# A change to a kernel

A Trainium2 kernel in Tile. Each change is traced through the code before it is run; then its result is given, and at the end why.

## The inputs

From the reference program:

~~~python
D_MODEL = 1024
BATCH = 1
SEQ = 1024
DEPTH = 2
MIX_WIDTH = D_MODEL
ATTN_WIDTH = MIX_WIDTH // 2
POOL_WIDTH = MIX_WIDTH - ATTN_WIDTH
HEAD_DIM = 64
N_HEADS = ATTN_WIDTH // HEAD_DIM
N_KV_HEADS = 2
GROUP = N_HEADS // N_KV_HEADS
KV_WIDTH = N_KV_HEADS * HEAD_DIM
WINDOW = 128
BLOCK = 128
ROT_DIM = HEAD_DIM // 4
ROPE_THETA = 500000.0
POOL_WINDOWS = (2, 4, 8, 16)
N_POOL_GROUPS = len(POOL_WINDOWS)
POOL_GROUP_WIDTH = POOL_WIDTH // N_POOL_GROUPS
IN_WIDTH = ATTN_WIDTH + 2 * KV_WIDTH + POOL_WIDTH
D_FF = ((int(np.ceil(8 * D_MODEL / 3)) + 255) // 256) * 256
N_MOD = 6
EPS = 1e-6
NEG_INF = -1e30
kernel_name = "hybrid_swa_sink_pool_swiglu_block"
_drawn_inputs = setup_inputs
def setup_inputs(seed: int = 0) -> dict:
    key = jax.random.key(seed)
    ks = jax.random.split(key, 20)
    f32 = jnp.float32
    def nrm(k, shape, scale):
        return jax.random.normal(k, shape, f32) * scale
    x = jax.random.normal(ks[0], (BATCH, SEQ, D_MODEL), f32)
    c = jax.random.normal(ks[1], (BATCH, D_MODEL), f32)
    offsets = jax.random.randint(ks[2], (BATCH, 1), 0, 4096, dtype=jnp.int32)
    positions = (offsets + jnp.arange(SEQ, dtype=jnp.int32)[None, :]).astype(jnp.int32)
    return {
        "x": x,
        "c": c,
        "positions": positions,
        "ada_w": nrm(ks[3], (DEPTH, D_MODEL, N_MOD * D_MODEL), D_MODEL ** -0.5),
        "ada_b": nrm(ks[4], (DEPTH, N_MOD * D_MODEL), 0.02),
        "w_in": nrm(ks[5], (DEPTH, D_MODEL, IN_WIDTH), D_MODEL ** -0.5),
        "b_in": nrm(ks[6], (DEPTH, IN_WIDTH), 0.02),
        "sinks": nrm(ks[7], (DEPTH, N_HEADS), 1.0),
        "pool_w": nrm(ks[8], (DEPTH, N_POOL_GROUPS, POOL_GROUP_WIDTH, POOL_GROUP_WIDTH), POOL_GROUP_WIDTH ** -0.5),
        "pool_scale": 1.0 + nrm(ks[9], (DEPTH, POOL_WIDTH), 0.1),
        "w_out": nrm(ks[10], (DEPTH, MIX_WIDTH, D_MODEL), MIX_WIDTH ** -0.5),
        "w_gate": nrm(ks[11], (DEPTH, D_MODEL, D_FF), D_MODEL ** -0.5),
        "w_up": nrm(ks[12], (DEPTH, D_MODEL, D_FF), D_MODEL ** -0.5),
        "w_down": nrm(ks[13], (DEPTH, D_FF, D_MODEL), D_FF ** -0.5),
        "g_pre_mix": 1.0 + nrm(ks[14], (DEPTH, D_MODEL), 0.02),
        "g_post_mix": 1.0 + nrm(ks[15], (DEPTH, D_MODEL), 0.02),
        "g_pre_ffn": 1.0 + nrm(ks[16], (DEPTH, D_MODEL), 0.02),
        "g_post_ffn": 1.0 + nrm(ks[17], (DEPTH, D_MODEL), 0.02),
    }
def setup_inputs(seed=0):
    import zlib
    import numpy as np
    out = dict(_drawn_inputs(seed))
    spreads = {}
    factors = {'b_in': 4.744,
     'sinks': 8.0,
     'g_pre_mix': 4.015,
     'g_post_mix': 3.755,
     'g_pre_ffn': 3.639,
     'g_post_ffn': 4.664}
    for name, (base, spread) in spreads.items():
        noise = np.random.default_rng([zlib.crc32(name.encode()), seed]).standard_normal(out[name].shape)
        drawn = base * np.exp(spread * noise) if base else spread * noise
        out[name] = __import__('jax').numpy.asarray(drawn.astype(out[name].dtype))
    for name, factor in factors.items():
        out[name] = (out[name] * factor).astype(out[name].dtype)
    return out
~~~

## The kernel

This version passes the check below. Parts that the changes do not touch are left out, as marked.

~~~python
import math
from contextlib import ExitStack
import numpy as np
import concourse.bass as bass
import concourse.tile as tile
from concourse import mybir
from concourse.masks import make_identity
from concourse._compat import with_exitstack
F32 = mybir.dt.float32
F32R = mybir.dt.float32r
BF16 = mybir.dt.bfloat16
I32 = mybir.dt.int32
AF = mybir.ActivationFunctionType
ALU = mybir.AluOpType
PSUM = bass.MemoryType.PSUM
DRAM = bass.MemoryType.DRAM
P = 128
S = 1024
D = 1024
DEPTH = 2
NH = 8
NKV = 2
GRP = NH // NKV
HD = 64
ATT = NH * HD
KVW = NKV * HD
QK = ATT + KVW
QKV = ATT + 2 * KVW
POOLW = D - ATT
INW = QKV + POOLW
DFF = 2816
NFF = DFF // P
NPAIR = NFF // 2
KD = D // P
T = 512
NT = T // P
NHALF = S // T
WINDOWS = (2, 4, 8, 16)
HALO = 16
EPS = 1e-6
THETA = 500000.0
ROT = HD // 4
RH = ROT // 2
NEG = -1e30
SCALE = HD ** -0.5
RSQRT_MAGIC = 1597463007.0
ROUND_MAGIC = 12582912.0
def two_pi_parts():
    parts, rest = [], 2.0 * math.pi
    for _ in range(6):
        step = 2.0 ** (math.floor(math.log2(rest)) - 5)
        part = math.floor(rest / step) * step
        parts.append(part)
        rest -= part
    parts.append(float(np.float32(rest)))
    return parts
# ... lines 57 to 79 left out
):
    nc = tc.nc
    const = ctx.enter_context(tc.tile_pool(name="const", bufs=1))
    sb = ctx.enter_context(tc.tile_pool(name="sb", bufs=1))
    ps = ctx.enter_context(tc.tile_pool(name="ps", bufs=1, space=PSUM))
    dr = ctx.enter_context(tc.tile_pool(name="dr", bufs=1, space=DRAM))
    SHARED = dict(
        hT=8, fn=4, raw=2, hi=3, lo=3, sa=2, sb=2, ar=2, ada=1, ph=3,
        junk=1, st=12, rs=8, ss=4, halo=8, G=1, rows=1, cols=2, colp=4, sk=2,
    )
    REGIONS = dict(
        mix=dict(cfa=2, cfb=2, qkv=6, bqkv=1, uT=4, pt=2, vz=5, rt=1, qT=1, pth=2, pwh=1, pwl=1),
        up=dict(t2=8, t1=8, t3=8, b22=8, t4=8),
        down=dict(one_b21=1, two_b21=5, one_b12=1, two_b12=5, one_b22=1, two_b22=5, bh=5, bl=2),
    )
    now = {}
    def region(name):
        if "pool" in now:
            now.pop("pool").release()
        if name:
            now.update(name=name, pool=tc.alloc_tile_pool(name=name, bufs=1, reuse_waits="tile"))
    def t_(tag, shape, dt=F32):
        if tag in SHARED:
            return sb.tile(shape, dt, tag=tag, name=tag, bufs=SHARED[tag])
        return now["pool"].tile(shape, dt, tag=tag, name=tag, bufs=REGIONS[now["name"]][tag])
    WIDE = dict(raw=2048, hi=1024, lo=1024)
    def part(tag, n=512):
        tile_, used = now.get(tag, (None, WIDE[tag]))
        if used + n > WIDE[tag]:
            tile_, used = t_(tag, [P, WIDE[tag]], F32 if tag == "raw" else F32R), 0
        now[tag] = (tile_, used + n)
        return tile_[:, used : used + n]
    region("mix")
    def acc_bank():
        return ps.tile([P, 512], F32, tag="acc", name="acc", bufs=4)
    def msc_bank():
        return ps.tile([P, 512], F32, tag="msc", name="msc", bufs=3)
    eye = t_("G", [P, D])[:, :P]
    make_identity(nc, eye)
    ident_r = const.tile([P, P], F32R, name="ident")
# ... lines 120 to 123 left out
    ones_r = const.tile([P, 1], F32R, name="ones_r")
# ... lines 125 to 129 left out
    picks = const.tile([P, 7], F32R, name="picks")
    nc.vector.tensor_copy(picks, pick_row)
    mask = const.tile([P, 2, 2 * P], F32, name="mask")
# ... lines 133 to 144 left out
    tpos = const.tile([P, HALO], I32, name="tpos")
    nc.gpsimd.iota(tpos, pattern=[[1, HALO]], base=1, channel_multiplier=0)
    rcnt = const.tile([P, len(WINDOWS), HALO], F32, name="rcnt")
# ... lines 148 to 150 left out
    c_raw = const.tile([P, KD], F32, name="c_raw")
    nc.sync.dma_start(c_raw, c[0].rearrange("(p j) -> p j", j=KD))
    c_act = const.tile([P, KD], F32, name="c_act")
    nc.scalar.activation(c_act, c_raw, AF.Silu)
    NB = S // P
    pos_i = const.tile([P, NB], I32, name="pos_i")
    nc.gpsimd.dma_start(pos_i, positions[0].rearrange("(t p) -> p t", p=P))
    cos_t = const.tile([P, NB, RH], F32, name="cos_t")
    sin_t = const.tile([P, NB, RH], F32, name="sin_t")
    ang = t_("pt", [P, NB, RH])
    turns = t_("pt", [P, NB, RH])
    pos_f = const.tile([P, NB], F32, name="pos_f")
    inv_freq = (THETA ** (-np.arange(0, ROT, 2) / ROT)).astype(np.float32)
    def rotary_tables(prev):
        after(nc.vector.tensor_copy(pos_f, pos_i), prev)
        for i in range(RH):
            nc.vector.tensor_scalar(ang[:, :, i], pos_f, float(inv_freq[i]), None, op0=ALU.mult)
        nc.vector.tensor_scalar(turns, ang, 1.0 / (2.0 * math.pi), None, op0=ALU.mult)
        nc.vector.tensor_scalar(turns, turns, ROUND_MAGIC, None, op0=ALU.add)
        nc.vector.tensor_scalar(turns, turns, ROUND_MAGIC, None, op0=ALU.subtract)
        for part in two_pi_parts():
            nc.vector.scalar_tensor_tensor(ang, turns, -part, ang, op0=ALU.mult, op1=ALU.add)
        nc.vector.tensor_scalar(ang, ang, math.pi, -math.pi, op0=ALU.min, op1=ALU.max)
        nc.scalar.activation(sin_t, ang, AF.Sin)
        nc.vector.scalar_tensor_tensor(cos_t, ang, -1.0, ang, op0=ALU.mult, op1=ALU.max)
        nc.vector.tensor_scalar(cos_t, cos_t, -1.0, math.pi / 2.0, op0=ALU.mult, op1=ALU.add)
        nc.scalar.activation(cos_t, cos_t, AF.Sin)
    def split(hi, lo, src):
        nc.scalar.activation(hi, src, AF.Copy)
        nc.vector.tensor_sub(lo, src, hi.bitcast(F32))
    def weight(*srcs):
        raw = part("raw")
        for psl, view, src in srcs:
            dst = raw[psl]
            if view:
                dst = dst.rearrange("p (a b) -> p a b", a=view)
            nc.sync.dma_start(dst, src)
        hi, lo = part("hi"), part("lo")
        split(hi, lo, raw)
        return hi, lo
    def after(ins, prev):
        tc.add_manual_dep(
            ins.ins, prev.ins.name,
            mybir.DependencyInfo(mybir.DependencyClass.NoSync, mybir.DependencyReason.DATA),
            reason="order on the same engine",
        )
    ALLP = slice(0, P)
    tiles = [slice(t * P, (t + 1) * P) for t in range(NT)]
    def mm3(dst, lh, ll, rh, rl, first, last, prev=None):
        ins = nc.tensor.matmul(dst, lh, rh, start=first, stop=False)
        if prev is not None:
            after(ins, prev)
        nc.tensor.matmul(dst, lh, rl, start=False, stop=False)
        return nc.tensor.matmul(dst, ll, rh, start=False, stop=last)
    def rsqrt_mean(ss, n):
        a = t_("rs", [P, 8])[:, :n]
        y = t_("rs", [P, 8])[:, :n]
        z = t_("rs", [P, 8])[:, :n]
        nc.vector.tensor_scalar(a, ss, 1.0 / D, EPS, op0=ALU.mult, op1=ALU.add)
        nc.vector.tensor_scalar(
            y.bitcast(I32), a.bitcast(I32), -0.5, RSQRT_MAGIC, op0=ALU.mult, op1=ALU.add
        )
        for _ in range(3):
            nc.vector.scalar_tensor_tensor(z, y, -0.5, a, op0=ALU.mult, op1=ALU.mult)
            nc.vector.tensor_mul(z, z, y)
            nc.vector.scalar_tensor_tensor(y, z, 1.5, y, op0=ALU.add, op1=ALU.mult)
        return y
    def ada_sum(l, n0, got):
        src = ada_w[l].rearrange("(p j) n -> p j n", j=KD)
        acc, ws = None, []
        for j in range(0, KD + 2, 2):
            for i, w in enumerate(ws, j - 2):
                if i == 0:
                    acc = t_("ada", [P, 512])
                    nc.vector.tensor_scalar(acc, w, c_act[:, 0:1], None, op0=ALU.mult)
                else:
                    nc.vector.scalar_tensor_tensor(
                        acc, w, c_act[:, i : i + 1], acc, op0=ALU.mult, op1=ALU.add
                    )
            ws = []
            if j < KD:
                for i in (j, j + 1):
                    w = t_("ar", [P, 512])
                    nc.sync.dma_start(w, src[:, i, n0 : n0 + 512])
                    ws.append(w)
                yield
        got += [t_("ph", [P, 512], F32R), t_("ph", [P, 512], F32R)]
        split(*got, acc)
        yield
    NROW = 6 * KD + 2 * KD + 4 + 4
    def load_cols(l):
        rows = t_("rows", [P, P])[:NROW]
        r = 0
        for src, n in (
            (ada_b[l], 6 * KD), (g_pre_mix[l], KD), (g_pre_ffn[l], KD),
            (pool_scale[l], 4), (b_in[l, QKV:INW], 4),
        ):
            (nc.sync if l else nc.scalar).dma_start(rows[r : r + n, :], src.rearrange("(r p) -> r p", p=P))
            r += n
        bank = msc_bank()
        nc.tensor.transpose(bank[:, :NROW], rows, ident[:NROW, :NROW])
        cols = t_("cols", [P, NROW])
        nc.vector.tensor_copy(cols, bank[:, :NROW])
        return cols
    CW = 2 * P
    def ada_first_load(n0):
        src = ada_w[0].rearrange("(p j) n -> p j n", j=KD)
        tags = {0: ("cfa",) * 2, 1: ("cfb",) * 2, 2: ("sa", "sa", "sb", "sb"), 3: ("cfa",) * 2}[n0 // CW]
        nj = KD // len(tags)
        ws = []
        for i, tag in enumerate(tags):
            w = t_(tag, [P, nj, 2, CW])
            for m, part in enumerate((1, 0)):
                c0 = part * D + n0
                nc.sync.dma_start(w[:, :, m, :], src[:, i * nj : (i + 1) * nj, c0 : c0 + CW])
            ws += [w[:, j].rearrange("p m n -> p (m n)") for j in range(nj)]
        return ws
    def ada_first_sum(ws):
        acc = t_("ar", [P, 512])
        last = nc.vector.tensor_scalar(acc, ws[0], c_act[:, 0:1], None, op0=ALU.mult)
        for j in range(1, KD):
            last = nc.vector.scalar_tensor_tensor(acc, ws[j], c_act[:, j : j + 1], acc, op0=ALU.mult, op1=ALU.add)
        return acc, last
    def ada_first_row(ws):
        bank = msc_bank()
        for j in range(KD):
            nc.tensor.matmul(bank[0:1, :], c_act[:, j : j + 1], ws[j], start=j == 0, stop=j == KD - 1)
        row = t_("ar", [P, 512])[0:1]
        nc.scalar.activation(row, bank[0:1, :], AF.Copy)
        return row
    def ada_first_ab(n0, acc, cols, ab):
        bank = msc_bank()
        for i in range(4):
            nc.tensor.matmul(
                bank[:, i : i + 1], acc[:, i * P : (i + 1) * P], ones[: acc.shape[0], 0:1], start=True, stop=True
            )
        o = slice(n0 // P, n0 // P + 2)
        for m, part in enumerate((1, 0)):
            k0 = part * KD + n0 // P
            nc.vector.tensor_add(ab[:, m, o], bank[:, 2 * m : 2 * m + 2], cols[:, k0 : k0 + 2])
        ada_scale(ab, 0, o, cols)
    def ada_scale(ab, sub, o, cols):
        g0 = 6 * KD + sub * KD
        nc.vector.scalar_tensor_tensor(
            ab[:, 0, o], ab[:, 0, o], 1.0, cols[:, g0 + o.start : g0 + o.stop], op0=ALU.add, op1=ALU.mult
        )
    def ada_pair(l, sub, cols, ab):
        held = {}
        def close(r, hi, lo):
            if r == 0:
                held["bank"] = msc_bank()
            dst, pick = held["bank"][0:4, :], picks[:, 3 - r : 7 - r]
            nc.tensor.matmul(dst, pick, hi, start=r == 0, stop=False)
            nc.tensor.matmul(dst, pick, lo, start=False, stop=r == 3)
            if r < 3:
                return
            rows = t_("ar", [P, 512])[0:4]
            nc.scalar.activation(rows, dst, AF.Copy)
            bank = msc_bank()
            for i in range(4):
                nc.tensor.transpose(bank[:, 4 * i : 4 * i + 4], rows[:, i * P : (i + 1) * P], ident[0:4, 0:4])
            tv = bank[:, 0:16].rearrange("p (i m o) -> p m o i", i=4, m=2)
            for m in range(2):
                k0 = (3 * sub + 1 - m) * KD
                nc.vector.tensor_add(
                    ab[:, m, :].rearrange("p (o i) -> p o i", o=2), tv[:, m],
                    cols[:, k0 : k0 + KD].rearrange("p (o i) -> p o i", o=2),
                )
            ada_scale(ab, sub, slice(0, KD), cols)
        return [
            (l, (3 * sub + 1 - r // 2) * D + r % 2 * 512, lambda hi, lo, r=r: close(r, hi, lo))
# ... lines 322 to 324 left out
    def ada_gate(l, sub):
        gates[l, sub] = row = dr.tile([1, D], F32, tag="gate", name="gate", bufs=2 * DEPTH)
        def close(half, hi, lo):
            n0 = (3 * sub + 2) * D + half * 512
            o = slice(half * 512, half * 512 + 512)
            gb = t_("ar", [P, 512])[0:1]
            gg = t_("ar", [P, 512])[0:1]
            nc.sync.dma_start(gb, ada_b[l : l + 1, n0 : n0 + 512])
            nc.sync.dma_start(gg, (g_post_ffn if sub else g_post_mix)[l : l + 1, o])
            bank = msc_bank()
            nc.tensor.matmul(bank[0:1, :], picks[:, 3:4], hi, start=True, stop=False)
# ... lines 336 to 340 left out
            (l, (3 * sub + 2) * D + half * 512, lambda hi, lo, half=half: close(half, hi, lo))
            for half in range(2)
        ]
    def load_gate(l, sub):
        G = t_("G", [P, D])
        nc.sync.dma_start(G, gates[l, sub].to_broadcast([P, D]))
        return G
    ADA = KD // 2 + 1
    def ada_stream(jobs):
        for l, n0, close in jobs:
            got = []
            yield from ada_sum(l, n0, got)
            close(*got)
    spill, normed = {}, {}
    for h in range(NHALF):
        spill[h] = x[0, h * T : (h + 1) * T, :]
    def square_sum(ss, t, i, src):
        junk = t_("junk", [P, 512], BF16)
        nc.scalar.activation(
            junk, src, AF.Square, accum_out=ss[:, 2 * t + i : 2 * t + i + 1]
        )
    def inv_rms(ss):
        n = ss.shape[1] // 2
        sm = t_("rs", [P, 8])
        nc.vector.tensor_reduce(
            sm[:, :n], ss.rearrange("p (t i) -> p t i", i=2), axis=mybir.AxisListType.X, op=ALU.add
        )
        return rsqrt_mean(sm[:, :n], n)
    def stats(xs):
        ss = t_("rs", [P, 8])
        for t in range(NT):
            for i in range(2):
                square_sum(ss, t, i, xs[t][:, i * 512 : (i + 1) * 512])
        return inv_rms(ss)
    def normalise(h, xs, rstd, keep=False):
        dst = None if keep else dr.tile([T, D], F32, tag=f"n{h}", name=f"n{h}", bufs=2)
        for t in range(NT):
            if t % 2 == 0:
                last = nc.vector.tensor_scalar(xs[t], xs[t], rstd[:, t : t + 1], None, op0=ALU.mult)
            else:
                nc.scalar.activation(xs[t], xs[t], AF.Copy, scale=rstd[:, t : t + 1])
            if not keep:
                nc.sync.dma_start(dst[t * P : (t + 1) * P, :], xs[t])
        normed[h] = dst
        return last
    def pre_norm_raw(h, k, ab, prev=None, xs=None, hf=None):
        if xs is None:
            xk = part("raw").rearrange("p (t n) -> p t n", t=NT)
            nc.sync.dma_start(
                xk, normed[h].rearrange("(t p) n -> p t n", p=P)[:, :, k * P : (k + 1) * P]
            )
            src = [xk[:, t, :] for t in range(NT)]
        else:
            src = [xt[:, k * P : (k + 1) * P] for xt in xs]
        bank = msc_bank()
        for t in range(NT):
            ins = nc.tensor.transpose(bank[:, t * P : (t + 1) * P], src[t], ident)
            if prev is not None:
                after(ins, prev)
        hf = part("raw") if hf is None else hf
        scale, shift = ab[:, 0, k : k + 1], ab[:, 1, k : k + 1]
        nc.scalar.activation(hf, bank, AF.Identity, bias=shift, scale=scale)
        return hf
    def pre_norm_piece(h, k, ab, prev=None, xs=None, keep=None, hf=None):
        hf = pre_norm_raw(h, k, ab, prev, xs, hf)
        if keep is not None:
            nc.sync.dma_start(keep, hf)
        both = t_("hT", [P, 2 * T], F32R)
        hi, lo = both[:, 0:T], both[:, T : 2 * T]
        split(hi, lo, hf)
        return hi, lo
    def load_residual(h, tag="cfa"):
        xs = []
        for t in range(NT):
            if t % 2 == 0:
                big = t_(tag, [P, 4, T]).rearrange("p (t i) n -> p t (i n)", t=2)
            nc.sync.dma_start(big[:, t % 2, :], spill[h][t * P : (t + 1) * P, :])
            xs.append(big[:, t % 2, :])
        return xs
    def post_norm(h, fn, ss, xs):
        rstd = inv_rms(ss)
        yield
        new = dr.tile([T, D], F32, tag=f"x{h}", name=f"x{h}", bufs=2)
        sq = t_("rs", [P, 8])
        for t in range(NT):
            for i in range(2):
                cs = slice(i * 512, (i + 1) * 512)
                nc.vector.scalar_tensor_tensor(
                    fn[t][:, cs], fn[t][:, cs], rstd[:, t : t + 1], xs[t][:, cs], op0=ALU.mult, op1=ALU.add
                )
                square_sum(sq, t, i, fn[t][:, cs])
            nc.sync.dma_start(new[t * P : (t + 1) * P, :], fn[t])
            yield
        spill[h] = new
        normalise(h, fn, inv_rms(sq), True)
        yield
    def scaled_add(fn, rstd, G, xt):
        nc.vector.scalar_tensor_tensor(fn, fn, rstd, G, op0=ALU.mult, op1=ALU.mult)
        nc.vector.tensor_add(fn, fn, xt)
    def post_ffn(h, fn, ss, G, keep):
        rstd = inv_rms(ss)
        new = dr.tile([T, D], F32, tag=f"x{h}", name=f"x{h}", bufs=2)
        sq = t_("rs", [P, 8])
        for t in range(NT):
            rows = slice(t * P, (t + 1) * P)
            for i in range(2):
                cs = slice(i * 512, (i + 1) * 512)
                xt = t_("ar", [P, 512])
                nc.sync.dma_start(xt, spill[h][rows, cs])
                scaled_add(fn[t][:, cs], rstd[:, t : t + 1], G[:, cs], xt)
# ... lines 451 to 453 left out
        spill[h] = new
        normalise(h, fn, inv_rms(sq), keep)
        yield
    def finish(h, t, fn, ss, G, xt=None):
        rstd = inv_rms(ss[:, 2 * t : 2 * t + 2])
        rows = slice(t * P, (t + 1) * P)
        for i in range(2):
            cs = slice(i * 512, (i + 1) * 512)
            if xt is None:
                x_ = t_("ar", [P, 512])
                nc.sync.dma_start(x_, spill[h][rows, cs])
                scaled_add(fn[t][:, cs], rstd, G[:, cs], x_)
            else:
                nc.vector.scalar_tensor_tensor(
                    fn[t][:, cs], fn[t][:, cs], rstd, xt[:, cs], op0=ALU.mult, op1=ALU.add
                )
            nc.sync.dma_start(out[0, h * T + rows.start : h * T + rows.stop, cs], fn[t][:, cs])
    def natural_proj(fn, left, wsrc, ss, G):
        K = len(left)
        for nh in range(2):
            cs = slice(nh * 512, (nh + 1) * 512)
            banks = [acc_bank() for _ in range(NT)]
            for k in range(K):
                wh, wl = weight(*wsrc(k, nh))
                lh, ll = part("hi"), part("lo")
                split(lh, ll, left[k])
                for t in range(NT):
                    mm3(banks[t], lh[:, tiles[t]], ll[:, tiles[t]], wh, wl, k == 0, k == K - 1)
                yield
            for t in range(NT):
                square_sum(ss, t, nh, banks[t])
                nc.vector.tensor_mul(fn[t][:, cs], banks[t], G[:, cs])
    def run(stream, steps=0, *others):
        others = [[o, n, 0] for o, n in others]
        i = 0
        for _ in stream:
            i += 1
            for o in others:
                while o[2] * steps < o[1] * i:
                    o[2] += 1
                    next(o[0], None)
    def drain(stream):
        for _ in stream:
            pass
    vz_zero = const.tile([P, HD], F32, name="vz_zero")
    nc.vector.memset(vz_zero, 0.0)
    halos = {}
    attn = {}
    def kv_pass(l, hT, par, qkvs, pairs=None):
        if pairs:
            dsts = [pairs[t // 2][:, t % 2 * 256 : t % 2 * 256 + 256] for t in range(NT)]
        else:
            dsts = [acc_bank()[:, :256] for _ in range(NT)]
        def rows(k):
            return weight(
                (ALLP, 2, w_in[l, k * P : (k + 2) * P, ATT:QKV].rearrange("(a p) n -> p a n", p=P))
            )
# ... lines 511 to 514 left out
        for k in range(KD):
            if k % 2 == 0:
                (wh, wl), ahead = ahead or rows(k), None
            elif pairs and k + 1 < KD:
                ahead = rows(k + 1)
            cs = slice(k % 2 * 256, k % 2 * 256 + 256)
            hi, lo = hT[k]
            for t in range(NT):
                first, second = pairs and t % 2 == 0, pairs and t % 2 == 1
                other = mm3(
                    dsts[t], hi[:, tiles[t]], lo[:, tiles[t]], wh[:, cs], wl[:, cs],
                    k == 0 and not second, k == KD - 1 and not first,
                    other if second and k in (0, KD - 1) else None,
                )
            if k % 2 == 1:
                yield
        for t in range(NT):
            nc.vector.tensor_add(qkvs[t][:, ATT:QKV], dsts[t], par["bq"][:, ATT:QKV])
    def q_pass(l, hT, par, qkvs, first=False):
        banks = [acc_bank() for _ in range(NT)]
        def rows(k):
            return weight((ALLP, None, w_in[l, k * P : (k + 1) * P, 0:ATT]))
# ... lines 537 to 540 left out
        for k in range(KD):
            wh, wl = ahead or rows(k)
            ahead = rows(k + 1) if first and k + 1 < KD else None
            hi, lo = hT[k]
            for t in range(NT):
                mm3(banks[t], hi[:, tiles[t]], lo[:, tiles[t]], wh, wl, k == 0, k == KD - 1)
            yield
        for t in range(NT):
            nc.vector.tensor_add(qkvs[t][:, 0:ATT], banks[t], par["bq"][:, 0:ATT])
    def u_pass(l, h, hT, cols, uts, piece_read):
        banks = [acc_bank() for _ in range(4)]
        for k in range(KD):
            wh, wl = weight((ALLP, None, w_in[l, k * P : (k + 1) * P, QKV:INW]))
            for g in range(4):
                sl = slice(g * P, (g + 1) * P)
                ins = mm3(banks[g], wh[:, sl], wl[:, sl], *hT[k], k == 0, k == KD - 1)
            piece_read(k, ins)
            yield
        for g in range(4):
            ut = t_("uT", [P, HALO + T])
            c0 = 6 * KD + 2 * KD + 4 + g
            nc.scalar.activation(ut[:, HALO:], banks[g], AF.Identity, bias=cols[:, c0 : c0 + 1])
            if h == 0:
                nc.gpsimd.memset(ut[:, 0:HALO], 0.0)
                halo = t_("halo", [P, HALO])
                nc.gpsimd.tensor_copy(halo, ut[:, T : T + HALO])
                halos[g] = halo
            else:
                nc.gpsimd.tensor_copy(ut[:, 0:HALO], halos[g])
            uts.append(ut)
    def att_rotary(blk, qkv):
        rot = qkv[:, 0:QK].rearrange("p (n d) -> p n d", d=HD)
# ... lines 573 to 600 left out
        hi, lo = stk[:, :, 0:4:3, :], stk[:, :, 1:3, :]
# ... lines 602 to 604 left out
        bank = msc_bank()
# ... lines 606 to 628 left out
        bank = msc_bank()
# ... lines 630 to 639 left out
        bank = msc_bank()
# ... lines 641 to 673 left out
    def att_probs(s):
        bank = msc_bank()
        for ck in range(2):
            for ii in range(2):
                i = 2 * ck + ii
                nc.tensor.transpose(
                    bank[:, i * P : (i + 1) * P], s[:, ii, ck * P : (ck + 1) * P], ident
                )
        ph = t_("pth", [P, 512], F32R)
        pl = t_("ph", [P, 512], F32R)
        split(ph, pl, bank)
        return ph, pl
    def att_values(blk, n, u, probs, cat, t):
        if n == 0 and u == 0:
            attn["pv"] = ps.tile([P, 512], F32, tag="pv", name="pv", bufs=1)
# ... lines 689 to 707 left out
    ATT_STEPS = NT * NKV * 4 + 3
    def attention(h, qkvs, nsink, cat):
        NG = NT * NKV
        prev, late = None, []
        def flush():
            while late:
                att_values(*late.pop(0))
# ... lines 715 to 742 left out
    POOL_STEPS = len(WINDOWS)
    def pool_mix(l, h, uts, cols, cat):
        raw = part("raw")
# ... lines 746 to 777 left out
        def wsrc(i, nh):
            k = order[i]
            cs = slice(nh * 512, (nh + 1) * 512)
            if k < GRP:
                return (
                    (slice(0, HD), None, w_out[l, k * HD : (k + 1) * HD, cs]),
                    (slice(HD, P), None, w_out[l, (GRP + k) * HD : (GRP + k + 1) * HD, cs]),
                )
            return ((ALLP, None, w_out[l, k * P : (k + 1) * P, cs]),)
# ... lines 787 to 789 left out
    HK = KD // 2
    B11, B12, B21, B22, T1, T2, T3, T4 = "b11", "b12", "b21", "b22", "t1", "t2", "t3", "t4"
    LEFTS = ("a11", "a12", "a22", "s1", "s2", "s3", "s4")
    def up_right():
        return {
            name: [
                [t_(name, [P, T], F32R) for _ in range(2)] for _ in range(HK)
            ]
            for name in (T2, T1, T3, B22, T4)
        }
# ... lines 800 to 812 left out
    def double(hi, lo, right):
        banks = [acc_bank() for _ in range(2)]
        for m, bank in enumerate(banks):
            for k in range(HK):
                sl = slice((m * HK + k) * P, (m * HK + k + 1) * P)
                mm3(bank, hi[:, sl], lo[:, sl], *right[k], k == 0, k == HK - 1)
        return banks
    def up_rows(w, l, kh, c0, c1):
        return w[l, kh * HK * P : (kh + 1) * HK * P, c0 * P : c1 * P].rearrange("(a p) n -> p a n", p=P)
    def halves_of(pair):
        return pair[:, 0:512], pair[:, 512:1024]
    def gated(dst, g, u):
        nc.scalar.activation(g, g, AF.Silu)
        nc.vector.tensor_mul(dst, g, u)
    def up_firsts(l, pairs, ops, kept, xs):
        jobs = [(p, kh) for p in pairs for kh in range(2)]
        def operand(p, kh):
            raw, hi, lo = part("raw", 1024), part("hi", 1024), part("lo", 1024)
            for half, w in zip(halves_of(raw), (w_gate, w_up)):
                nc.sync.dma_start(half.rearrange("p (a b) -> p a b", b=P), up_rows(w, l, kh, 2 * p, 2 * p + 1))
            split(hi, lo, raw)
            return hi, lo
# ... lines 835 to 855 left out
    def up_pair(l, p, ops, kept, xs):
# ... lines 857 to 861 left out
        X, C, U, E = (t_(tag, [P, D]) for tag in ("fn", "sa", "fn", "sb"))
# ... lines 863 to 866 left out
        def times(src, right):
            hi, lo = part("hi", 1024), part("lo", 1024)
            split(*(d.rearrange("p (a b) -> p a b", b=P) for d in (hi, lo)), src)
            return double(hi, lo, ops[right])
        def added(dst, banks, src):
            for m, bank in enumerate(banks):
                nc.vector.tensor_add(halves_of(dst)[m], bank, halves_of(src)[m])
        def keep(name, src):
            nc.sync.dma_start(kept[name][:, p, :], src)
        if xs is None:
            bank = times(a11, B11)
            for m in range(2):
# ... lines 879 to 882 left out
            gated(c0, c0, c1)
            keep("a11", c0)
            yield
        nc.vector.tensor_add(a21, a21, a22)
        nc.vector.tensor_sub(a11, a21, a11)
        bank = times(a11, T2)
# ... lines 889 to 892 left out
        bank = times(a11, T3)
        added(U, bank, X)
        yield
        bank = times(a21, T1)
        added(E, bank, U)
        added(X, bank, X)
        gated(e0, e0, e1)
        keep("a22", e0)
        yield
        bank = times(a12, B22)
        added(X, bank, X)
        gated(x0, x0, x1)
        nc.vector.tensor_add(e1, x0, e0)
        keep("s1", e1)
        nc.vector.tensor_sub(x1, e1, c0)
        keep("s2", x1)
        nc.vector.tensor_sub(x0, c0, x0)
        keep("s3", x0)
        yield
        bank = times(a22, T4)
        added(U, bank, U)
        gated(u0, u0, u1)
        keep("a12", u0)
        nc.vector.tensor_sub(u1, u0, x1)
        keep("s4", u1)
        yield
    DOWN_GROUPS = [(0, 1)] + [(p, p + 2) for p in range(1, NPAIR, 2)]
    def down_loads(l):
        wd = {name: [] for name in (B11, B21, B12, B22)}
        rows = w_down[l].rearrange("(q o p) n -> o p q n", o=2, p=P)
        def load(name, g):
            odd, dh = int(name[1]) - 1, int(name[2]) - 1
            p0, p1 = DOWN_GROUPS[g]
            tag = "hT" if name == B11 else ("one_" if p1 == 1 else "two_") + name
            w = t_(tag, [P, p1 - p0, 512])
            nc.sync.dma_start(w, rows[odd][:, p0:p1, dh * 512 : (dh + 1) * 512])
            wd[name].append(w)
        return wd, load
    def down(l, wd, load, kept, fn, ended, last):
        (c11, c12), (c21, c22) = [[[c[:, i * 512 : (i + 1) * 512] for c in fn[h]] for i in range(2)] for h in range(2)]
        b11, b21, b12, b22 = (wd[n] for n in (B11, B21, B12, B22))
        def combine(dst, a, b):
            def sums(g):
                nc.vector.tensor_sub(dst[g], a[g], b[g])
                return dst[g]
            return sums
        def add(dst, a, b):
            nc.vector.tensor_add(dst, a, b)
        def copy(dst, src):
            nc.scalar.activation(dst, src, AF.Copy)
        def e1(t, bank):
            copy(c21[t], bank)
        def e2(t, bank):
            add(c11[t], bank, c21[t])
        def e5(t, bank):
            copy(c22[t], bank)
        def e6(t, bank):
            add(c21[t], bank, c21[t])
            add(c22[t], c22[t], c21[t])
        def e3(t, bank):
            add(c12[t], bank, c22[t])
        def e7(t, bank):
            add(c22[t], bank, c22[t])
            add(c21[t], bank, c21[t])
        def e4(t, bank):
            add(c21[t], bank, c21[t])
        jobs = [
            ("p1", "a11", b11.__getitem__, e1), ("p2", "a12", b21.__getitem__, e2),
# ... lines 961 to 965 left out
        def left_of(a, p0, p1, c0, c1):
            n, w = p1 - p0, c1 - c0
            raw, lh, ll = (
                part(tag, 2 * w).rearrange("p (i n) -> p i n", n=w)[:, :n, :] for tag in ("raw", "hi", "lo")
            )
            nc.sync.dma_start(raw, kept[a][:, p0:p1, c0:c1])
            split(lh, ll, raw)
            return lh, ll
        def products(name, g, lh, ll, rights, banks, ts, evict):
            p0, p1 = DOWN_GROUPS[g]
            n = p1 - p0
            whole = g in (1, len(DOWN_GROUPS) - 1)
            for some in [range(n)] if whole else [(i,) for i in range(n)]:
                for t in ts:
                    sl = tiles[t - ts[0]]
                    for i in some:
                        mm3(
                            banks[t], lh[:, i, sl], ll[:, i, sl], *rights[i],
                            p0 + i == 0, p0 + i == NPAIR - 1,
                        )
                    if p1 == NPAIR and some[-1] == n - 1:
                        evict(t, banks[t])
                        ended(name, t)
        ahead = {"p1": B21, "p2": B12, "p5": B22}
        count = [0]
        for name, a, right, evict in jobs[:-1]:
            banks = [acc_bank() for _ in range(NT)]
            for g, (p0, p1) in enumerate(DOWN_GROUPS):
                n = p1 - p0
# ... lines 995 to 997 left out
                for i in range(n):
                    rights.append((t_("bh", [P, 512], F32R), t_("ph" if count[0] % 5 < 3 else "bl", [P, 512], F32R)))
                    count[0] += 1
                    split(*rights[i], src[:, i, :])
                if name in ahead:
                    load(ahead[name], g)
                if name == "p7":
                    right4(g)
                products(name, g, lh, ll, rights, banks, range(NT), evict)
                for _ in range(n):
                    yield
        name, a, _, evict = jobs[-1]
        kept4 = []
        for ts in ((0, 1), (2, 3)) if last else (range(NT),):
            banks = {t: acc_bank() for t in ts}
            for g, (p0, p1) in enumerate(DOWN_GROUPS):
                n = p1 - p0
                lh, ll = left_of(a, p0, p1, ts[0] * P, (ts[-1] + 1) * P)
                if len(kept4) == g:
                    tag = "one_" if p1 == 1 else "two_"
                    pair = [t_(tag + b, [P, n, 512], F32R) for b in (B12, B22)]
                    split(*pair, b21[g])
                    kept4.append([[r[:, i, :] for r in pair] for i in range(n)])
                products(name, g, lh, ll, kept4[g], banks, ts, evict)
                for _ in range(n):
                    yield
    state = {}
    def layer_cols(l):
        return dict(cols=load_cols(l), abm=t_("colp", [P, 2, KD]), abf=t_("colp", [P, 2, KD]))
    def layer_rows(l, d):
        bq = t_("bqkv", [P, QKV])
        eng = nc.sync
        eng.dma_start(bq, b_in[l : l + 1, 0:QKV].to_broadcast([P, QKV]))
        sk = t_("sk", [P, NH])
        eng.dma_start(sk, sinks[l : l + 1, :].to_broadcast([P, NH]))
        nc.vector.tensor_scalar(sk, sk, -1.0, None, op0=ALU.mult)
        d["bq"], d["nsink"] = bq, sk
    par = layer_cols(0)
    xs = []
    for t in range(NT):
        xt = t_("fn", [P, D])
        nc.sync.dma_start(xt, spill[0][t * P : (t + 1) * P, :])
        xs.append(xt)
    wss = [ada_first_load(0)]
    hts = {0: []}
    qkvs0 = [t_("qkv", [P, QKV]) for _ in range(NT)]
    queries0 = q_pass(0, hts[0], par, qkvs0, True)
    pv = ps.tile([P, 512], F32, tag="pv", name="pv", bufs=1)
    keys0 = kv_pass(0, hts[0], par, qkvs0, (pv, msc_bank()))
    acc = ada_first_row(wss[0])
    normalise(0, xs, stats(xs), True)
    next(queries0)
    next(keys0)
    wss.append(ada_first_load(CW))
    NB0 = D // CW
    def first_pieces(b):
        ada_first_ab(b * CW, acc, par["cols"], par["abm"])
        for k in (2 * b, 2 * b + 1):
            hf = t_("uT", [P, HALO + T])[:, :T]
            hts[0].append(pre_norm_piece(0, k, par["abm"], None, xs, None, hf))
    first_pieces(0)
    for b in range(NB0):
        if b + 1 < NB0:
            acc, last = ada_first_sum(wss[b + 1])
        next(queries0)
        if b + 2 < NB0:
            wss.append(ada_first_load((b + 2) * CW))
        elif b + 2 == NB0:
            layer_rows(0, par)
        else:
            xs1 = load_residual(1, "cfb")
        next(queries0)
        if b + 1 < NB0:
            first_pieces(b + 1)
        next(keys0)
    normalise(1, xs1, stats(xs1))
    rotary_tables(last)
    def ada_jobs(l):
        return ada_stream(ada_gate(l, 0) + ada_pair(l, 1, par["cols"], par["abf"]))
    FIRST = (3, 6)
    for l in range(DEPTH):
        cols = par["cols"]
        if l:
            region("mix")
            layer_rows(l, par)
        pieces = {}
        def piece_read(k, ins):
            pieces[k] = pre_norm_piece(1, k, par["abm"], ins)
        qkvs = {h: [] for h in range(NHALF)}
        uts = {h: [] for h in range(NHALF)}
        cats = {}
        qkvs[0] = [t_("qkv", [P, QKV]) for _ in range(NT)] if l else qkvs0
        def dense0():
            yield from q_pass(l, hts[0], par, qkvs[0]) if l else queries0
            yield from kv_pass(l, hts[0], par, qkvs[0]) if l else keys0
        side = ada_jobs(l)
        run(dense0(), 12 if l else 4, (side, 2 if l else 1))
        cats[0] = (t_("cfa", [P, 4, T]), t_("cfa", [P, 4, T]))
        qkvs[1] = [t_("qkv", [P, QKV]) for _ in range(NT)]
        att = attention(0, qkvs[0], par["nsink"], cats[0][0])
        def dense():
            yield from u_pass(l, 0, hts[0], cols, uts[0], piece_read)
            yield from kv_pass(l, pieces, par, qkvs[1])
            yield from q_pass(l, pieces, par, qkvs[1])
        def pool0():
            for _ in range(KD):
                yield
            yield from pool_mix(l, 0, uts[0], cols, cats[0][1])
        run(dense(), 2 * KD + 4, (att, ATT_STEPS + 2), (pool0(), 2 * KD + 4), (side, 16))
        drain(att)
        cats[1] = (t_("cfb", [P, 4, T]), t_("cfb", [P, 4, T]))
        G = load_gate(l, 0)
        fn, ss, out0 = mix_out(l, cats[0], G)
        att = attention(1, qkvs[1], par["nsink"], cats[1][0])
        run(out0, 2 * KD, (side, 4 * ADA), (att, 16))
        drain(side)
        drain(post_norm(0, fn, ss, load_residual(0)))
        run(u_pass(l, 1, pieces, cols, uts[1], lambda k, ins: None), KD, (att, 10))
        pool = pool_mix(l, 1, uts[1], cols, cats[1][1])
        kept0 = dr.tile([KD, P, T], F32, tag="h0", name="h0", bufs=DEPTH)
        hts0 = [pre_norm_piece(0, k, par["abf"], None, fn, kept0[k]) for k in range(KD)]
        ops = {B11: hts0[:HK], B21: hts0[HK:]}
        kept = {
            n: dr.tile([P, NPAIR, 512], F32, tag=f"keep{n}", name=f"keep{n}", bufs=DEPTH) for n in LEFTS
        }
        firsts_x = dr.tile([sum(FIRST), P, 1024], F32, tag="firsts", name="firsts", bufs=DEPTH)
# ... lines 1124 to 1129 left out
        drain(pool)
        xs = load_residual(1)
        fn, ss, out1 = mix_out(l, cats[1], G)
        for i, _ in enumerate(out1, 1):
            if i == 2 * KD:
                next(firsts[1])
        def second_norm():
            yield from post_norm(1, fn, ss, xs)
            region("up")
            ops.update(up_right())
            for k in range(HK):
                f0, f1 = (
                    pre_norm_raw(1, kk, par["abf"], None, fn, part_)
                    for kk, part_ in zip((k, k + HK), halves_of(t_("sa", [P, 2 * T])))
                )
                up_sums(k, f0, f1, kept0, ops)
                yield
# ... lines 1147 to 1150 left out
        if l + 1 < DEPTH:
            nxt = layer_cols(l + 1)
            jobs = ada_pair(l + 1, 0, nxt["cols"], nxt["abm"])
        side = ada_stream(ada_gate(l, 1))
        wd, load = down_loads(l)
        def ups():
            for p in range(NPAIR):
                for i, _ in enumerate(up_pair(l, p, ops, kept, firsts_x if p < sum(FIRST) else None)):
                    if p == NPAIR - 1 and i == 1:
                        for g in range(len(DOWN_GROUPS)):
                            load(B11, g)
                    yield
        run(ups(), 5 * NPAIR + 2 * (NPAIR - sum(FIRST)), (side, 2 * ADA + 4))
        drain(side)
        G = load_gate(l, 1)
        side = ada_stream(jobs)
        region("down")
        fn = [[t_(tag, [P, D]) for _ in range(NT)] for tag in ("fn",)]
        fn.append([t_(tag, [P, D]) for tag in ("sa", "sa", "sb", "sb")])
        ss = [t_("ss", [P, 8]) for _ in range(NHALF)]
        tail = []
        def ended(name, t):
            if name == "p2":
                square_sum(ss[0], t, 0, fn[0][t][:, 0:512])
            elif name == "p3":
                square_sum(ss[0], t, 1, fn[0][t][:, 512:D])
            elif name == "p7":
                square_sum(ss[1], t, 1, fn[1][t][:, 512:D])
                if not nxt:
                    nc.vector.tensor_mul(fn[1][t][:, 512:D], fn[1][t][:, 512:D], G[:, 512:D])
            elif name == "p4":
                square_sum(ss[1], t, 0, fn[1][t][:, 0:512])
                if not nxt:
                    nc.vector.tensor_mul(fn[1][t][:, 0:512], fn[1][t][:, 0:512], G[:, 0:512])
                    finish(1, t, fn[1], ss[1], G, tail[t])
        hts = {0: []}
        def between():
            for _ in range(5 * NPAIR):
                yield
            if not nxt:
                for t in range(NT):
                    xt = t_("hT", [P, D])
                    nc.sync.dma_start(xt, spill[1][t * P : (t + 1) * P, :])
                    tail.append(xt)
                    finish(0, t, fn[0], ss[0], G)
                    yield
                return
            yield from post_ffn(0, fn[0], ss[0], G, True)
            for k in range(KD):
                hts[0].append(pre_norm_piece(0, k, nxt["abm"], None, fn[0], None, t_("ada", [P, T])))
                yield
        run(
# ... lines 1203 to 1205 left out
        if nxt:
            drain(post_ffn(1, fn[1], ss[1], G, False))
            par = nxt
    region(None)
_INS = [
# ... lines 1211 to 1213 left out
_OUTS = [((1, S, D), "float32")]
def build(arrays):
    import concourse.bacc as _bacc
    nc = _bacc.Bacc("TRN2", target_bir_lowering=False, num_devices=1)
    args = []
    for name in _INS:
        a = arrays[f"in_{name}_dram"]
        args.append(
            nc.dram_tensor(f"in_{name}_dram", a.shape, mybir.dt.from_np(a.dtype), kind="ExternalInput").ap()
        )
    for i, (shape, dtype) in enumerate(_OUTS):
        dt = mybir.dt.from_np(np.dtype(dtype))
        args.append(nc.dram_tensor(f"out_{i}_dram", shape, dt, kind="ExternalOutput").ap())
    with tile.TileContext(nc) as tc:
        hybrid_decoder_kernel(tc, *args)
    return nc
def kernel(**inputs):
    from concourse.bass_utils import run_bass_kernel_spmd as _run
    arrays = {f"in_{name}_dram": np.ascontiguousarray(inputs[name]) for name in _INS}
    nc = build(arrays)
    r = _run(nc, [arrays], core_ids=[0])
    return r.results[0]["out_0_dram"]
~~~

## The check

Each version is built for the chip and then run in the instruction-level simulator with its race detector on. The run must end, and the outputs must be finite and agree with the reference within bounds. A version can fail by a data race, a semaphore race, a deadlock, NaN or inf, wrong values, a read of memory that it has not written, or a refusal by the build. The simulator fills memory that was never written with NaN and refuses most reads of bytes that still belong to an earlier tile. Tile gives a tile its slot at its first write; tiles of one tag take their slots in the order in which the code first writes them, while other ready work may be reordered; a deadlock over slots is found when the kernel is built. The race detector takes semaphore waits and drains, with what follows from them, as order. Queue order serves between TensorE's matmuls and transposes, except in the row-tile case below; on another engine it does not order a compute instruction's write after an earlier compute instruction's read, whatever the distance. It also counts as data races, when nothing orders them, two engines on one PSUM bank and 32-partition quadrant, reads included; two matmuls from different row tiles of one tiling mode into one bank and quadrant; and two Pool instructions in which different Q7 cores both read or both write the same 16 partitions, the cores being counted from each operand's start partition. A wait on an engine's compute instruction covers its earlier compute instructions. Most reads of SBUF or PSUM bytes last written under another tensor's name are refused, padding included.

## Change 1, to the kernel above

~~~diff
--- before.py
+++ after.py
@@ -265,12 +265,14 @@
                 nc.sync.dma_start(w[:, :, m, :], src[:, i * nj : (i + 1) * nj, c0 : c0 + CW])
             ws += [w[:, j].rearrange("p m n -> p (m n)") for j in range(nj)]
         return ws
-    def ada_first_sum(ws):
-        acc = t_("ar", [P, 512])
-        last = nc.vector.tensor_scalar(acc, ws[0], c_act[:, 0:1], None, op0=ALU.mult)
-        for j in range(1, KD):
-            last = nc.vector.scalar_tensor_tensor(acc, ws[j], c_act[:, j : j + 1], acc, op0=ALU.mult, op1=ALU.add)
-        return acc, last
+    def ada_first_sum(acc, ws, js):
+        for j in js:
+            c_ = c_act[:, j : j + 1]
+            if j == 0:
+                last = nc.vector.tensor_scalar(acc, ws[j], c_, None, op0=ALU.mult)
+            else:
+                last = nc.vector.scalar_tensor_tensor(acc, ws[j], c_, acc, op0=ALU.mult, op1=ALU.add)
+        return last
     def ada_first_row(ws):
         bank = msc_bank()
         for j in range(KD):
@@ -383,7 +385,14 @@
                 nc.sync.dma_start(dst[t * P : (t + 1) * P, :], xs[t])
         normed[h] = dst
         return last
-    def pre_norm_raw(h, k, ab, prev=None, xs=None, hf=None):
+    def pre_norm_raw(h, k, ab, prev=None, xs=None, hf=None, bank=None):
+        if bank is None:
+            bank = transposed(h, k, prev, xs)
+        hf = part("raw") if hf is None else hf
+        scale, shift = ab[:, 0, k : k + 1], ab[:, 1, k : k + 1]
+        nc.scalar.activation(hf, bank, AF.Identity, bias=shift, scale=scale)
+        return hf
+    def transposed(h, k, prev=None, xs=None):
         if xs is None:
             xk = part("raw").rearrange("p (t n) -> p t n", t=NT)
             nc.sync.dma_start(
@@ -397,12 +406,9 @@
             ins = nc.tensor.transpose(bank[:, t * P : (t + 1) * P], src[t], ident)
             if prev is not None:
                 after(ins, prev)
-        hf = part("raw") if hf is None else hf
-        scale, shift = ab[:, 0, k : k + 1], ab[:, 1, k : k + 1]
-        nc.scalar.activation(hf, bank, AF.Identity, bias=shift, scale=scale)
-        return hf
-    def pre_norm_piece(h, k, ab, prev=None, xs=None, keep=None, hf=None):
-        hf = pre_norm_raw(h, k, ab, prev, xs, hf)
+        return bank
+    def pre_norm_piece(h, k, ab, prev=None, xs=None, keep=None, hf=None, bank=None):
+        hf = pre_norm_raw(h, k, ab, prev, xs, hf, bank)
         if keep is not None:
             nc.sync.dma_start(keep, hf)
         both = t_("hT", [P, 2 * T], F32R)
@@ -1051,22 +1057,28 @@
     wss.append(ada_first_load(CW))
     NB0 = D // CW
     def first_pieces(b):
+        ks = (2 * b, 2 * b + 1)
+        banks = [transposed(0, k, None, xs) for k in ks]
         ada_first_ab(b * CW, acc, par["cols"], par["abm"])
-        for k in (2 * b, 2 * b + 1):
+        for k, bank in zip(ks, banks):
             hf = t_("uT", [P, HALO + T])[:, :T]
-            hts[0].append(pre_norm_piece(0, k, par["abm"], None, xs, None, hf))
+            hts[0].append(pre_norm_piece(0, k, par["abm"], None, xs, None, hf, bank))
     first_pieces(0)
     for b in range(NB0):
         if b + 1 < NB0:
-            acc, last = ada_first_sum(wss[b + 1])
-        next(queries0)
-        if b + 2 < NB0:
-            wss.append(ada_first_load((b + 2) * CW))
-        elif b + 2 == NB0:
-            layer_rows(0, par)
-        else:
-            xs1 = load_residual(1, "cfb")
-        next(queries0)
+            acc = t_("ar", [P, 512])
+        for i in range(2):
+            next(queries0)
+            if b + 1 < NB0:
+                last = ada_first_sum(acc, wss[b + 1], range(4 * i, 4 * i + 4))
+            if i:
+                continue
+            if b + 2 < NB0:
+                wss.append(ada_first_load((b + 2) * CW))
+            elif b + 2 == NB0:
+                layer_rows(0, par)
+            else:
+                xs1 = load_residual(1, "cfb")
         if b + 1 < NB0:
             first_pieces(b + 1)
         next(keys0)
~~~

### Trace

1. The diff, hunk by hunk.
 - `ada_first_sum(acc, ws, js)`: the caller now passes the `ar` tile, and the sum runs over a range of `j`. It touches tag `ar` (2 slots), `c_act` and the `cfa`/`cfb`/`sa`/`sb` weights.
 - `pre_norm_raw` gains `bank=None`. The transposes move into a new function `transposed`, which takes its PSUM tile from `msc_bank()` and returns it.
 - `pre_norm_piece` passes `bank` on.
 - `first_pieces(b)`: two `transposed` calls now stand before `ada_first_ab`, so two `msc` tiles are written before the `msc` tile of `ada_first_ab`.
 - Loop over `b`: the sum is cut into j 0-3 and j 4-7, placed after the two `next(queries0)` calls. The load, `layer_rows` or `load_residual` stays after the first `next`.

2. `ada_first_sum`: with `i` = 0 the range is 0..3, and with `i` = 1 it is 4..7. `j == 0` writes `acc` with `tensor_scalar`; the other seven accumulate into it. `acc` is read only in `first_pieces(b + 1)`, after both halves. For b = 3, `last` keeps its value from b = 2, and `rotary_tables(last)` receives a VectorE instruction. The operands are SBUF fp32 with a `[P, 1]` scalar, as before. All eight weights are covered.

3. Do weight slots break because the load now falls between the two halves? At b = 0 the load is block 2, tags `sa`,`sa`,`sb`,`sb`, while the sum reads block 1 in `cfb`. At b = 1 the load is block 3 in `cfa`, while the sum reads block 2 in `sa`/`sb`; the earlier `cfa` reader was `ada_first_row(wss[0])`, already issued. At b = 2 nothing goes into these tags and the sum reads `cfa`. At b = 3 `load_residual(1, "cfb")` follows the last reader of block 1, which ran at b = 0. Every load meets a slot whose readers come earlier in the code.

4. Tag `ar` has two slots. The row of `ada_first_row` takes one, then one `acc` per trip for b = 0, 1, 2. Each `acc` is read by four small matmuls in `ada_first_ab`, and the next-but-one `acc` needs that to have finished. In the printed lines nothing that the earlier `acc` needs waits on the later one, as long as the matmuls of `ada_first_ab` can run. Whether they can is a PSUM question, taken next.

5. PSUM budget: `acc` 4 banks, `msc` 3, `pv` 1, which makes 8 of 8. The Trainium skill's PSUM page gives 8 banks of 2 KiB per partition, and a `[P, 512]` F32 tile is one whole bank. So `msc` has three slots and cannot borrow a fourth.

6. Who holds `msc` for a long time? `keys0 = kv_pass(0, hts[0], par, qkvs0, (pv, msc_bank()))`: one `msc` tile is `pairs[1]`, the accumulator for t = 2, 3. It gets its slot at its first write, the k = 0 matmul. Part of `kv_pass` is left out, but the first `next(keys0)` runs with `hts[0]` empty, and `hi, lo = hT[k]` would raise an index error there, so that call must stop before the k loop. The second `next(keys0)`, at the end of trip b = 0, does k = 0 and 1 (`if k % 2 == 1: yield`) and writes the tile. Its only printed readers are `nc.vector.tensor_add(qkvs[t][:, ATT:QKV], dsts[t], ...)` after k = 7. Matmuls for k = 2..7 also access it. So from the end of b = 0 until the pieces k = 2..7 exist, one of the three slots is occupied.

7. `first_pieces(0)`, before the loop. The banks of `load_cols` and `ada_first_row` are copied out by VectorE and ScalarE and released without needing anything later. The transposes for k = 0 and k = 1 take two slots and `ada_first_ab` takes the third. The `keys0` tile is not yet written. Three of three: this trip goes through, after which the activations free the two transpose banks.

8. Trip b = 0: `next(queries0)` twice uses `acc` banks, not `msc`. `first_pieces(1)` again writes two transpose banks and one `ada_first_ab` bank. `keys0` has still not written, because `next(keys0)` comes after. Three of three again, and they can drain. Then `next(keys0)` writes its `msc` tile, so the held count becomes 1.

9. Trip b = 1, `first_pieces(2)`, with k = 4 and 5. In tag order the first writes are: transposes of k = 4 (slot 2 of 3), transposes of k = 5 (slot 3 of 3), then `nc.tensor.matmul(bank[:, i : i + 1], acc[...])` in `ada_first_ab`, which needs a fourth. Which of the three holders can be released first?
 - The bank of k = 4 is read by `nc.scalar.activation(hf, bank, AF.Identity, bias=shift, scale=scale)`, where `shift` and `scale` are `ab[:, 1, 4:5]` and `ab[:, 0, 4:5]`.
 - Those columns are written by `nc.vector.tensor_add(ab[:, m, o], bank[:, 2 * m : 2 * m + 2], ...)` with `o = slice(4, 6)`, whose `bank` is exactly the tile waiting for a slot.
 - The bank of k = 5 is the same, through columns 5.
 - The `keys0` tile needs k = 4..7 of `hT`, which come out of those activations through `split`.
 All three releases depend on the tile that waits for a release. That is a cycle.

10. Can reordering open it? Tiles of one tag are first written in code order, so the `ada_first_ab` bank cannot overtake the transposes of k = 5, nor can `keys0`, written in trip b = 0, be put behind them. Other ready work does not help: columns 4 and 5 of `ab` have no other writer before the activations read them. Could `keys0` end early? Its accumulation runs to `k == KD - 1`, so it cannot.

11. Check against the version before: there `ada_first_ab` came first, its bank was freed by the two `tensor_add` reads, and only then did the transposes take the two slots left beside `keys0`. Each transpose bank was freed by an activation whose `ab` columns were already made. Two free slots were enough; the new order needs three at once.

12. The remaining edits: `transposed` is defined before any call runs; its `xs is None` path still takes `part("raw")` before `hf`, as earlier, and `up`-region callers pass `bank=None` and get one `msc` tile as before. The `hf` tiles in `uT` (4 slots) and `hT` (8 slots) keep their counts. No new operand type or unwritten read appears.

13. Weighing: the one fault is the slot cycle over `msc` in trip b = 1, certain by counting and met while Tile allocates slots at build, before any data is computed. The forecast is a deadlock reported by the build.

Verdict before the run: it deadlocks (chance of passing: 3 in 100).

### Result

The version deadlocked.

~~~text
DeadlockException: Deadlock detected!
Tile vz_1329 (needed by I-1331, InstTensorCopy from kernel.py::595) is waiting for a slot of tag 'vz' (without tag= or offset=, a tile's tag is its name) of pool 'mix' (bufs=5); all of that tag's slots are held by vz_742, vz_743, vz_750, vz_965, vz_966.
Tile msc_416 (needed by I-417, InstMatmult from kernel.py::286) is waiting for a slot of tag 'msc' (without tag= or offset=, a tile's tag is its name) of pool 'ps' (bufs=3); all of that tag's slots are held by msc_152, msc_406, msc_411.
Tile ar_795 (needed by I-796, InstDMACopy from kernel.py::234) is waiting for a slot of tag 'ar' (without tag= or offset=, a tile's tag is its name) of pool 'sb' (bufs=2); all of that tag's slots are held by ar_359, ar_461.
Tile hi_709 (needed by I-711, InstActivation from kernel.py::179) is waiting for a slot of tag 'hi' (without tag= or offset=, a tile's tag is its name) of pool 'sb' (bufs=3); all of that tag's slots are held by hi_386, hi_464, hi_549.
Tile raw_873 (needed by I-916, InstDMACopy from kernel.py::187) is waiting for a slot of tag 'raw' (without tag= or offset=, a tile's tag is its name) of pool 'sb' (bufs=2); all of that tag's slots are held by raw_707, raw_814.
If the tiles on a line above must be live at the same time, raise bufs= for their tag or give some of them another tag.
  line 1245, in kernel: nc = build(arrays)
  line 1239, in build: with tile.TileContext(nc) as tc:
~~~

## Trying a fix

Step 9 found it. On the `msc` line, `msc_416` is the `ada_first_ab` bank, `msc_152` the `keys0` accumulator, `msc_406` and `msc_411` the transposes of k = 4 and 5. A repair must leave one slot before `ada_first_ab`; hoisting only the first transpose keeps the aim.

~~~diff
--- before.py
+++ after.py
@@ -1059,5 +1059,5 @@
     def first_pieces(b):
         ks = (2 * b, 2 * b + 1)
-        banks = [transposed(0, k, None, xs) for k in ks]
+        banks = [transposed(0, ks[0], None, xs), None]
         ada_first_ab(b * CW, acc, par["cols"], par["abm"])
         for k, bank in zip(ks, banks):
~~~

Beside `keys0`, the early transpose and the `ada_first_ab` bank make three of three `msc` slots. The two `tensor_add` reads free the latter, so the second transpose, made inside `pre_norm_raw` because its bank is None, can take that slot. The order of `raw`, `hi`, `lo`, `uT` and `hT` tiles is unchanged. The waits on `vz`, `ar`, `hi` and `raw` are likely consequences; a hidden fault in the split sum is the remaining risk, and it looks small. Chance of passing: 91 in 100.

The patched version passed the check.

The run confirms the slot count: with one transpose bank ahead, the `msc` tiles fit. The patch reorders only `msc` tiles, so the waits on `vz`, `ar`, `hi` and `raw` needed no repair of their own. The patch cures the fault without added ordering. It gives up part of the change: the second set of transposes in each `first_pieces` call again comes after `ada_first_ab`. The regrouped sum passed only together with the rest and is not proven alone; the patched version was not run on a chip.

## Why change 1 failed

The rule that decides is that tiles of one tag are first written in code order, and a tile takes its slot at that first write; it comes from the stated rules of the check, with the count of three from `bufs=3` in `msc_bank()`. Before the change `ada_first_ab` came before both sets of transposes, so its bank could be released by reads that needed no later tile.

On a chip. The build stops while the instructions are being ordered, so no program exists and nothing reaches a chip.

The trace in hindsight. The forecast was right. Step 9 decided it, resting on the three slots of step 5 and the lifetime of the `keys0` bank in step 6. Step 6 inferred the first stop of `kv_pass` across left-out lines, from the index error that an empty `hT` would give.

Step 11 is false in "only then did the transposes take the two slots left": with `keys0` and the `ada_first_ab` bank holding two of three slots, the k = 4 transposes could take the third at once, and only those of k = 5 had to wait. Its conclusion that two free slots were enough stands. Step 10 is also wrong that columns 4 and 5 of `ab` have no other writer: `ada_scale` rewrites `ab[:, 0, o]` at the end of `ada_first_ab`, but it reads what the `tensor_add` wrote there, so the cycle is unchanged.

The result bears out step 10's answer that reordering could not open the cycle. The patched version keeps the split sum of steps 2 to 4 and passes with it.

To carry over. When PSUM transposes are hoisted ahead of the step that makes their scale and shift, count the tag's slots with every long-lived accumulator of the same tag included, and check that some holder can be released without the tile that is waiting.
